# A change to a kernel

A Trainium2 kernel in raw Bass. Each change is traced through the code before it is run; then its result is given, and at the end why.

## The inputs

From the reference program:

~~~python
D_MODEL = 1024
BATCH = 1
SEQ = 256
DEPTH = 2
N_MIXERS = 4
N_CONV = (DEPTH + 3) // N_MIXERS
N_SGU = (DEPTH + 2) // N_MIXERS
N_GDN = (DEPTH + 1) // N_MIXERS
N_MLA = DEPTH // N_MIXERS
N_DENSE = (DEPTH + 1) // 2
N_MOE = DEPTH // 2
DEEPNORM_ALPHA = (2 * DEPTH) ** 0.25
DEEPNORM_BETA = (8 * DEPTH) ** -0.25
CONV_WIDTH = 31
SGU_CHUNK = 128
SGU_GROUPS = 8
SGU_HALF = 2 * D_MODEL
GDN_HEADS = 8
GDN_DK = 128
GDN_DV = 128
GDN_CONV = 4
GDN_CHUNK = 64
GDN_QKV = 2 * GDN_HEADS * GDN_DK + GDN_HEADS * GDN_DV
GDN_PROJ = GDN_QKV + GDN_HEADS * GDN_DV + 2 * GDN_HEADS
MLA_HEADS = 8
MLA_Q_RANK = 512
MLA_KV_RANK = 256
MLA_NOPE = 128
MLA_ROPE = 64
MLA_V = 128
ROPE_THETA = 10000.0
Q_BLOCK = 128
FFN_HIDDEN = 7 * D_MODEL // 2
N_EXPERTS = 8
TOP_K = 2
MOE_BLOCK = 256
kernel_name = "hybrid_conv_sgu_gdn_mla_moe_deepnorm_adaln"
~~~

The reference program's inputs, by name, type and shape:

~~~text
x: float32 [1, 256, 1024]
c: float32 [1, 1024]
positions: int32 [1, 256]
ada_w: float32 [2, 1024, 6144]
ada_b: float32 [2, 6144]
ln_g: float32 [2, 2, 1024]
ln_b: float32 [2, 2, 1024]
conv_w_in: float32 [1, 1024, 2048]
conv_dw: float32 [1, 31, 1024]
conv_dw_b: float32 [1, 1024]
conv_ln_g: float32 [1, 1024]
conv_ln_b: float32 [1, 1024]
conv_w_out: float32 [1, 1024, 1024]
sgu_w_in: float32 [1, 1024, 4096]
sgu_b_in: float32 [1, 4096]
sgu_ln_g: float32 [1, 2048]
sgu_ln_b: float32 [1, 2048]
sgu_w_s: float32 [1, 8, 128, 128]
sgu_b_s: float32 [1, 8, 128]
sgu_w_out: float32 [1, 2048, 1024]
gdn_w_in: float32 [0, 1024, 4112]
gdn_conv: float32 [0, 4, 3072]
gdn_a_log: float32 [0, 8]
gdn_dt_bias: float32 [0, 8]
gdn_norm_g: float32 [0, 128]
gdn_w_out: float32 [0, 1024, 1024]
mla_w_in: float32 [0, 1024, 832]
mla_q_norm_g: float32 [0, 512]
mla_kv_norm_g: float32 [0, 256]
mla_w_uq: float32 [0, 512, 1536]
mla_w_ukv: float32 [0, 256, 2048]
mla_w_out: float32 [0, 1024, 1024]
ffn_w_in: float32 [1, 1024, 7168]
ffn_w_out: float32 [1, 3584, 1024]
moe_router: float32 [1, 1024, 8]
moe_w_in: float32 [1, 8, 1024, 7168]
moe_w_out: float32 [1, 8, 3584, 1024]
~~~

## The kernel

This version passes the check below. Parts that the changes do not touch are left out, as marked.

~~~python
from contextlib import ExitStack
import concourse.bass as bass
from concourse import mybir
ALU = mybir.AluOpType
ACT = mybir.ActivationFunctionType
F32 = mybir.dt.float32
F32R = mybir.dt.float32r
I32 = mybir.dt.int32
U32 = mybir.dt.uint32
P = 128
BANK = 512
SLOTS = 7
UNIT = 2048
HALF = UNIT // 2
def hybrid_trunk(nc, x, c, ada_w, ada_b, ln_g, ln_b, conv_w_in, conv_dw, conv_dw_b, conv_ln_g,
                 conv_ln_b, conv_w_out, sgu_w_in, sgu_b_in, sgu_ln_g, sgu_ln_b, sgu_w_s, sgu_b_s,
                 sgu_w_out, ffn_w_in, ffn_w_out, moe_router, moe_w_in, moe_w_out, out):
    _, S, D = x.shape
    NT = S // P
    KC = D // P
    F = ffn_w_out.shape[1]
    NJ = F // BANK
    FC = F // P
    E = moe_router.shape[2]
    TAPS = conv_dw.shape[1]
    PADL = TAPS - 1
    HS = sgu_w_out.shape[1]
    HC = HS // P
    G = sgu_w_s.shape[1]
    GW = HS // G
    DEPTH = ada_w.shape[0]
    ALPHA = (2 * DEPTH) ** 0.25
    SEG = 6
    ADB = SEG * D // BANK
    XS = 32
    CAP = P + XS
    NCOL = E + 4
    INU = 4 * NJ
    OUTU = FC // 2
    FFU = INU + OUTU
    DVE_CH = 5
    DIAGS = (KC - DVE_CH) * TAPS
    assert S <= 2 * CAP and E * CAP >= S and 4 * (CAP + 1) > 2 * S
    assert NT == 2 and KC == 8 and FC % 4 == 0 and FFU % SLOTS == 0 and SEG * D // P == 48
    def in_unit(w, col, kh):
        return w.rearrange("(k p) n -> p k n", p=P)[:, 4 * kh:4 * kh + 4, col:col + BANK]
    def out_unit(w, m):
        return w.rearrange("(k p) n -> p k n", p=P)[:, 2 * m:2 * m + 2, :]
    units, ada_at, split_at = [], [], []
    def add_ada(layer, b):
        for kh in range(2):
            ada_at.append(len(units))
            units.append(("ada", len(ada_at) - 1, in_unit(ada_w[layer], b * BANK, kh)))
    def add_split(ap):
        split_at.append(len(units))
        units.append(("split", len(split_at) - 1, ap))
# ... lines 57 to 64 left out
    CONV_OUT = len(split_at)
    for m in range(KC // 2):
        add_split(out_unit(conv_w_out[0], m))
    FFN = len(split_at)
# ... lines 69 to 75 left out
    SGU = len(split_at)
# ... lines 77 to 79 left out
    SGU_OUT = len(split_at)
    for m in range(HC // 2):
        add_split(out_unit(sgu_w_out[0], m))
    MOE = len(split_at)
    MOE_AT = len(units)
    assert MOE_AT % SLOTS == 0 and MOE % 2 == 0
    with ExitStack() as ctx:
        def sem(name):
            return ctx.enter_context(nc.semaphore(name))
        def sb(name, shape, dt=F32):
            return ctx.enter_context(nc.sbuf_tensor(name, shape, dt))
# ... lines 91 to 93 left out
        xs = sb("xs", [P, NT, D])
# ... lines 95 to 102 left out
        iota = sb("iota", [P, P])
# ... lines 104 to 118 left out
        ps = ctx.enter_context(nc.psum_tensor("ps", [P, 8, BANK], F32))
        ARENA = 80
        sb("arena", [P, ARENA * 256])
        base = nc.sbuf_base - ARENA * 1024
        def at(kib, name, shape, dt=F32):
            return nc.alloc_sbuf_tensor_at(name, shape, dt, offset=int(base + kib * 1024))
# ... lines 125 to 148 left out
        hid_lo = at(52, "hid_lo", [P, FC, S], F32R)
        vv = at(24, "vv", [P, NT, HS])
        uu = at(40, "uu", [P, NT, HS])
        s_lng = at(56, "s_lng", [P, HS])
        s_lnb = at(64, "s_lnb", [P, HS])
        brow = at(72, "brow", [P, 2, BANK])
        uT_hi = at(0, "uT_hi", [P, HC, S], F32R)
        uT_lo = at(56, "uT_lo", [P, HC, S], F32R)
        acc = at(0, "acc", [P, NT, D])
        oneh = at(8, "oneh", [P, NT, P])
        ggate = at(9, "ggate", [P, NT, P])
        ggT = at(10, "ggT", [P, 2 * NT, P])
        xe32 = at(24, "xe32", [P, KC, P])
        xe_hi = at(28, "xe_hi", [P, KC, P], F32R)
        xe_lo = at(32, "xe_lo", [P, KC, P], F32R)
        eh_hi = at(36, "eh_hi", [P, FC, P], F32R)
        eh_lo = at(50, "eh_lo", [P, FC, P], F32R)
        ye = at(64, "ye", [P, D])
        e_sil = at(68, "e_sil", [P, 1, BANK])
        e_hid = at(70, "e_hid", [P, 1, BANK])
        hidx_T = at(16, "hidx_T", [P, FC, XS])
        xx = at(20, "xx", [P, KC, XS])
        ggx = at(21, "ggx", [P, NT, P])
        yex = at(72, "yex", [P, D])
        silx = at(76, "silx", [P, P])
        hidx = at(76.5, "hidx", [P, P])
        onehx = at(77, "onehx", [P, NT, XS])
        iotax = at(77.5, "iotax", [P, P])
        small_at = [12 * 1024]
        def small(name, cols, dt=F32):
            t = nc.alloc_sbuf_tensor_at(name, [P, *cols], dt, offset=base + small_at[0])
            n = 4
            for d in cols:
                n *= d
            small_at[0] += (n + 31) // 32 * 32
            assert small_at[0] <= 16 * 1024
            return t
# ... lines 186 to 199 left out
        before = small("before", [E])
# ... lines 201 to 204 left out
        XF = 8
        meta = small("meta", [XF + 1 + NCOL])
        metai = small("metai", [XF + 1 + NCOL], I32)
        landed = [sem(f"landed{i}") for i in range(SLOTS)]
        x_landed, vec_landed, misc_landed = sem("x_landed"), sem("vec_landed"), sem("misc_landed")
        rows_landed, gb_landed = sem("rows_landed"), sem("gb_landed")
        sln_landed = sem("sln_landed")
        brow_landed = [sem("brow_landed0"), sem("brow_landed1")]
        stored = sem("stored")
        consts, pool_step, ws_masked = sem("consts"), sem("pool_step"), sem("ws_masked")
        hi_ready, lo_ready, half_used = sem("hi_ready"), sem("lo_ready"), sem("half_used")
        ada_used, ada_copied, ada_sums, ada_out = sem("ada_used"), sem("ada_copied"), sem("ada_sums"), sem("ada_out")
        vec_ps, vec_out, ws_ps, ws_out = sem("vec_ps"), sem("vec_out"), sem("ws_ps"), sem("ws_out")
        csil_ready, modb_ready, iota_ready = sem("csil_ready"), sem("modb_ready"), sem("iota_ready")
        pad_zero = sem("pad_zero")
        xT_ps, h32_out, h_ready = sem("xT_ps"), sem("h32_out"), sem("h_ready")
        sig_out, glu_out, diag_ready, diag_used = sem("sig_out"), sem("glu_out"), sem("diag_ready"), sem("diag_used")
        taps_out, dconv_out = sem("taps_out"), sem("dconv_out")
        mean_ps, centred, squared, var_ps, cvar, cdev, normed, cact, y_ready = (
# ... lines 224 to 231 left out
        logit_ps, mdif, mgate, mask_ready, rank_ps, meta_ready = (
            sem(n) for n in ("logit_ps", "mdif", "mgate", "mask_ready", "rank_ps", "meta_ready"))
        pick_ready, picked_ps, xe32_out, xe_ready = (
            sem(n) for n in ("pick_ready", "picked_ps", "xe32_out", "xe_ready"))
        ggT_ps, ggT_out, ye_ready, spread_ps, acc_out = (
            sem(n) for n in ("ggT_ps", "ggT_out", "ye_ready", "spread_ps", "acc_out"))
        dve_step, dve_turn, dve_last = sem("dve_step"), sem("dve_turn"), sem("dve_last")
        SB = ((6, 7), (4, 5))
        XB = (4, 2)
        YB = (6, 0)
        def flat(t):
            return t.rearrange("p a b -> p (a b)")
        def tok(t):
            return slice(t * P, (t + 1) * P)
        def wait_landed(eng, pos):
            eng.wait_ge(landed[pos % SLOTS], 16 * (pos // SLOTS + 1))
        block = ctx.enter_context(nc.Block())
        @block.sync
        def _(sp):
            for r0, n, vec in ((0, 48, ada_b[0]), (48, 48, ada_b[1]), (96, 8, c[0]), (104, 8, conv_dw_b[0]),
                               (112, 8, conv_ln_g[0]), (120, 8, conv_ln_b[0])):
                sp.dma_start(vecs[r0:r0 + n, :], vec.rearrange("(j p) -> j p", p=P)).then_inc(vec_landed, 16)
            sp.dma_start(vecs2[0:24, :], ln_g.rearrange("l n (j p) -> (l n j) p", p=P)[0:24, :]).then_inc(vec_landed, 16)
            sp.dma_start(vecs2[24:48, :], ln_b.rearrange("l n (j p) -> (l n j) p", p=P)[0:24, :]).then_inc(vec_landed, 16)
            for pos, (kind, n, src) in enumerate(units):
                if pos >= SLOTS:
                    k0, n0, _ = units[pos - SLOTS]
                    if k0 == "ada":
                        sp.wait_ge(ada_used, n0 + 1)
                    else:
                        sp.wait_ge(lo_ready, 2 * n0 + 2)
                dst = ring[:, pos % SLOTS, :].rearrange("p (k n) -> p k n", k=src.shape[1])
                sp.dma_start(dst, src).then_inc(landed[pos % SLOTS], 16)
                if pos == 1:
                    sp.dma_start(xs[:, :, :], x[0].rearrange("(t p) d -> p t d", p=P)).then_inc(x_landed, 16)
            w_in = moe_w_in[0].rearrange("e (k p) n -> e p k n", p=P)
            w_out = moe_w_out[0].rearrange("e (k p) n -> e p k n", p=P)
            def expert(e, i):
                for u in range(FFU):
                    sp.wait_ge(half_used, i * (2 * FFU) + (2 * (MOE + u - SLOTS) + 2))
                    if u < INU:
                        j, part, kh = u // 4, (u % 4) // 2, u % 2
                        src = w_in[bass.ds(e, 1), :, 4 * kh:4 * kh + 4, part * F + j * BANK:part * F + (j + 1) * BANK]
                    else:
                        src = w_out[bass.ds(e, 1), :, 2 * (u - INU):2 * (u - INU) + 2, :]
                    k = src.shape[2]
                    src = src.rearrange("e p k n -> (e p) k n")
                    dst = ring[:, u % SLOTS, :].rearrange("p (k n) -> p k n", k=k)
                    sp.dma_start(dst, src).then_inc(landed[u % SLOTS], 16)
            with sp.Fori(0, E) as i:
                expert(i, i)
            sp.wait_ge(meta_ready, 1)
            items = sp.value_load(metai[0:1, 4:5], min_val=E, max_val=NCOL - 1)
            with sp.If(items > E):
                with sp.Fori(E, items) as i:
                    e = sp.value_load(metai[0:1, bass.ds(i - E, 1)], min_val=0, max_val=E - 1)
                    expert(e, i)
                sp.nop()
            for t in range(NT):
                sp.wait_ge(x_ready, 2 * 3 + t + 1)
                sp.dma_start(out[0, tok(t), :], xs[:, t, :]).then_inc(stored, 16)
            sp.wait_ge(stored, 16 * NT)
        @block.gpsimd
        def _(pool):
            pool.memset(ident[:, :], 0.0).then_inc(pool_step, 1)
            pool.memset(ones[:, :], 1.0).then_inc(pool_step, 1)
            pool.memset(tri[:, :], 0.0).then_inc(pool_step, 1)
            pool.memset(sel4[:, :], 0.0).then_inc(pool_step, 1)
            pool.iota(iota_i[:, :], pattern=[[1, P]], base=0, channel_multiplier=0).then_inc(pool_step, 1)
            pool.wait_ge(pool_step, 5)
            pool.affine_select(out=ident[:, :], in_=ident[:, :], compare_op=ALU.not_equal, fill=1.0, base=0,
# ... lines 303 to 319 left out
            def norm_rows(q):
                pool.wait_ge(rows_used, q)
                pool.dma_start(lng[:, :], ln_g[q // 2, q % 2].partition_broadcast(P)).then_inc(rows_landed, 16)
                pool.dma_start(lnb[:, :], ln_b[q // 2, q % 2].partition_broadcast(P)).then_inc(rows_landed, 16)
# ... lines 324 to 337 left out
        def _(pe):
            def three(o, a_hi, a_lo, b_hi, b_lo, start, stop):
                nc.tensor.matmul(o, a_hi, b_hi, start=start, stop=False)
                nc.tensor.matmul(o, a_hi, b_lo, start=False, stop=False)
                return nc.tensor.matmul(o, a_lo, b_hi, start=False, stop=stop)
            def ada_rows(n, bank):
                if n:
                    pe.wait_ge(ada_copied, n)
                for kh in range(2):
                    pos = ada_at[2 * n + kh]
                    wait_landed(pe, pos)
                    for g in range(4):
                        mm = nc.tensor.matmul(ps[32 * g:32 * g + 32, bank, :], csil[:, 4 * kh + g, :],
                                              ring[:, pos % SLOTS, g * BANK:(g + 1) * BANK],
                                              start=(kh == 0), stop=(kh == 1), skip_group_check=True)
                    mm.then_inc(ada_used, 1)
            def ada_finish(n, bank):
                b = n % ADB
                pe.wait_ge(ada_copied, n + 1)
                if b // 2 in (2, 5):
                    mm = nc.tensor.matmul(ps[:, bank, :], sel4[:, :], modrow[:, :], start=True, stop=True)
                else:
                    for j in range(4):
                        mm = nc.tensor.matmul(ps[:, bank, 4 * b + j:4 * b + j + 1], modrow[:, tok(j)],
                                              sel4[:, 0:1], start=True, stop=True)
                mm.then_inc(ada_sums, 1)
            def turn_x(q, t):
                if q:
                    pe.wait_ge(x_ready, 2 * (q - 1) + t + 1)
                for k in range(KC):
                    mm = nc.tensor.transpose(ps[:, XB[t] + k // 4, (k % 4) * P:(k % 4 + 1) * P],
                                             xs[:, t, tok(k)], ident[:, :])
                mm.then_inc(xT_ps, 1)
            def out_unit_rows(h, hb, a_hi, a_lo, kc, nt, first, last, extra=None):
                pe.wait_ge(lo_ready, h + 1)
                for t in range(nt):
                    for dh in range(2):
                        mm = three(ps[:, YB[t] + dh, :], a_hi[:, kc, tok(t)], a_lo[:, kc, tok(t)],
                                   w_hi[:, hb, dh * BANK:(dh + 1) * BANK], w_lo[:, hb, dh * BANK:(dh + 1) * BANK],
                                   first, last)
                if extra is not None:
                    mm = extra_out(extra, hb % 2, kc)
                mm.then_inc(half_used, 1)
            def in_half_rows(hb, a_hi, a_lo, k0, t, bank):
                for kk in range(2):
                    k = k0 + kk
                    mm = three(ps[:, bank + t, :], a_hi[:, k, tok(t)], a_lo[:, k, tok(t)],
                               w_hi[:, hb, kk * BANK:(kk + 1) * BANK], w_lo[:, hb, kk * BANK:(kk + 1) * BANK],
                               k == 0, k == KC - 1)
                return mm
            def in_unit_rows(h, hb, a_hi, a_lo, k0, nt, bank, extra=None):
                pe.wait_ge(lo_ready, h + 1)
                for t in range(nt):
                    mm = in_half_rows(hb, a_hi, a_lo, k0, t, bank)
                if extra is not None:
                    mm = extra_in(extra, hb % 2, k0, bank + 1)
                mm.then_inc(half_used, 1)
            def first_block(h0, q):
                for t in range(NT):
                    pe.wait_ge(h_ready, 2 * q + t + 1)
                    for s in range(4):
                        if t == 0:
                            pe.wait_ge(lo_ready, h0 + s + 1)
                        if t == 0 and s == 1:
                            turn_x(q, 1)
                        mm = in_half_rows((h0 + s) % 4, hT_hi, hT_lo, 2 * s, t, 0)
                        if t:
                            mm.then_inc(half_used, 1)
# ... lines 406 to 419 left out
            def extra_in(slot, s, k0, bank):
                for kk in range(2):
                    for g in range(4):
                        w0 = s * HALF + kk * BANK + g * P
                        mm = nc.tensor.matmul(ps[32 * g:32 * g + 32, bank, 0:P], xx[:, k0 + kk, :],
                                              ring[:, slot, w0:w0 + P], start=(k0 + kk == 0),
                                              stop=(k0 + kk == KC - 1), skip_group_check=True)
                return mm
            def extra_out(slot, s, kc):
                for g in range(4):
                    w0 = s * HALF + g * (D // 4)
                    mm = nc.tensor.matmul(ps[32 * g:32 * g + 32, 1, 0:D // 4], hidx_T[:, kc, :],
                                          ring[:, slot, w0:w0 + D // 4], start=(kc == 0), stop=(kc == FC - 1),
                                          skip_group_check=True)
                return mm
            def swiglu(h0, c0, nt, a_hi, a_lo, hid, e_hi, e_lo, after, extra=False):
                for u in range(FFU):
                    j, b_part, kh = u // 4, (u % 4) // 2, u % 2
                    if nt == NT and u < 2:
                        if u == 0:
                            first_block(h0, 1)
                    elif nt == NT and u >= FFU - 2:
                        if u == FFU - 2:
                            last_rows(h0 + (2 * FFU - 4), e_hi, e_lo, FC)
                    elif u < INU:
                        if kh == 0:
                            pe.wait_ge(hid_out if b_part else silu_out, c0 + j)
                        for s in range(2):
                            in_unit_rows(h0 + (2 * u + s), (2 * u + s) % 4, a_hi, a_lo, 4 * kh + 2 * s, nt,
                                         2 * b_part, u % SLOTS if extra else None)
                    else:
                        for s in range(2):
                            kc = 2 * (u - INU) + s
                            if kc % 4 == 0:
                                pe.wait_ge(hidT_lo, c0 + (kc // 4 + 1))
                            if u == INU and s == 0:
                                pe.wait_ge(silu_out, c0 + NJ)
                            out_unit_rows(h0 + (2 * u + s), (2 * u + s) % 4, e_hi, e_lo, kc, nt,
                                          kc == 0, kc == FC - 1, u % SLOTS if extra else None)
                    if u % 4 == 1 and 5 <= u <= INU + 1:
                        j = (u - 5) // 4
                        pe.wait_ge(hid_out, c0 + (j + 1))
                        pe.wait_ge(hidT_lo, c0 + j)
                        for t in range(nt):
                            for f in range(4):
                                mm = nc.tensor.transpose(ps[:, 4 + t, f * P:(f + 1) * P], hid[:, t, tok(f)],
                                                         ident[:, :])
                        if nt == 1:
                            mm = nc.tensor.transpose(ps[:, 5, 0:P], hidx[:, :], ident[:, :])
                        mm.then_inc(hidT_ps, 1)
                    after(u)
# ... lines 471 to 498 left out
            for i in range(8):
                blk, part, kh = i // 4, (i % 4) // 2, i % 2
                if blk and kh == 0:
                    pe.wait_ge(glu_out if part else sig_out, 1)
                for s in range(2):
                    h = 2 * i + s
                    pe.wait_ge(lo_ready, h + 1)
                    for ch in range(4):
                        for kk in range(2):
                            k = 4 * kh + 2 * s + kk
                            w = slice(kk * BANK + ch * P, kk * BANK + (ch + 1) * P)
                            mm = three(ps[:, 4 * part + ch, 0:S], w_hi[:, h % 4, w], w_lo[:, h % 4, w],
                                       hT_hi[:, k, :], hT_lo[:, k, :], k == 0, k == KC - 1)
                    mm.then_inc(half_used, 1)
            pe.wait_ge(glu_out, 2)
            for n in range(4, ADB):
# ... lines 515 to 523 left out
            for n, ch in enumerate(order):
                if n in (0, 5):
                    pe.wait_ge(taps_out, 2 if n == 0 else 5)
                if n == 2:
                    pe.wait_ge(dconv_out, KC - DVE_CH)
# ... lines 529 to 543 left out
            def ada_between(u):
                if u < INU and u % 2 and u // 2 < ADB:
                    ada_rows(ADB + u // 2, 6)
                if u < INU and u % 2 == 0 and 1 <= u // 2 <= ADB:
                    n = ADB + u // 2 - 1
                    pe.wait_ge(ada_out, n)
                    ada_finish(n, 7)
                if u == INU - 1:
                    pe.wait_ge(ada_out, 2 * ADB)
# ... lines 553 to 570 left out
            for r in range(2 * NT * 2):
                t, m = r % 2, r // 2
                pe.wait_ge(gated, NT if r else NT)
                if r >= 4:
                    pe.wait_ge(uT_lo_out, r - 3)
# ... lines 576 to 596 left out
            nc.tensor.matmul(ps[:, 7, 0:E], tri[:, :], mask[:, 0, :], start=True, stop=True)
            nc.tensor.matmul(ps[:, 7, E:2 * E], ones[:, :], mask[:, 0, :], start=True, stop=False)
            nc.tensor.matmul(ps[:, 7, E:2 * E], tri[:, :], mask[:, 1, :], start=False, stop=True)
            nc.tensor.matmul(ps[:, 7, 2 * E:3 * E], ones[:, :], mask[:, 0, :], start=True, stop=False)
            nc.tensor.matmul(ps[:, 7, 2 * E:3 * E], ones[:, :], mask[:, 1, :], start=False, stop=True)\
                .then_inc(rank_ps, 1)
            def pick():
                for k in range(KC):
                    for t in range(NT):
                        nc.tensor.matmul(ps[:, 2 * (k // 4), (k % 4) * P:(k % 4 + 1) * P],
                                         xs[:, t, tok(k)], oneh[:, t, :], start=(t == 0), stop=(t == NT - 1))
                for k in range(KC):
                    for t in range(NT):
                        mm = nc.tensor.matmul(ps[:, 3, k * XS:(k + 1) * XS], xs[:, t, tok(k)], onehx[:, t, :],
                                              start=(t == 0), stop=(t == NT - 1))
                mm.then_inc(picked_ps, 1)
            def spread(extra):
                for t in range(NT):
                    for dh in range(2):
                        cols = slice(dh * BANK, (dh + 1) * BANK)
                        mm = nc.tensor.matmul(ps[:, SB[t][dh], :], ggT[:, t, :], ye[:, cols], start=True,
                                              stop=not extra)
                        if extra:
                            mm = nc.tensor.matmul(ps[:, SB[t][dh], :], ggT[:, NT + t, :], yex[:, cols],
                                                  start=False, stop=True)
                mm.then_inc(spread_ps, 1)
            def spread_last(flag):
                with pe.If(flag > 0):
                    spread(True)
                with pe.Else():
                    spread(False)
                pe.nop()
# ... lines 629 to 662 left out
        def _(act):
            def split(pos_slot, landed_count, h, hb, first):
                if first:
                    act.wait_ge(landed[pos_slot], landed_count)
                return nc.scalar.activation(w_hi[:, hb, :], ring[:, pos_slot, (hb % 2) * HALF:(hb % 2 + 1) * HALF],
                                            ACT.Copy).then_inc(hi_ready, 1)
            def split_unit(n):
                pos = split_at[n]
                for s in range(2):
                    h = 2 * n + s
                    if h >= 4:
                        act.wait_ge(half_used, h - 3)
                    split(pos % SLOTS, 16 * (pos // SLOTS + 1), h, h % 4, s == 0)
            def ada_copy(n, bank):
                act.wait_ge(ada_used, 2 * n + 2)
                if n:
                    act.wait_ge(ada_sums, n)
                nc.scalar.activation(modrow[:, :], ps[:, bank, :], ACT.Copy).then_inc(ada_copied, 1)
            def modulate(q, gain, shift, tiles=(0, 1)):
                for t in tiles:
                    act.wait_ge(xT_ps, 2 * q + t + 1)
                    if t == 0 and q == 0:
                        act.wait_ge(ada_out, 4)
                    elif t == 0:
                        act.wait_ge(ab_ready, q)
                    for k in range(KC):
                        op = nc.scalar.activation(h32[:, k, tok(t)], ps[:, XB[t] + k // 4, (k % 4) * P:(k % 4 + 1) * P],
                                                  ACT.Identity, bias=shift[:, k:k + 1], scale=gain[:, k:k + 1])
                    op.then_inc(h32_out, 1)
            def deviation(q, t):
                act.wait_ge(var_ready, 2 * q + t + 1)
                nc.scalar.activation(dev[:, t:t + 1], var[:, t:t + 1], ACT.Sqrt).then_inc(dev_ready, 1)
            def next_stage(q, n):
                split_unit(n)
                deviation(q, 0)
                split_unit(n + 1)
                modulate(q + 1, ab[:, q, 0, :], ab[:, q, 1, :], (0,))
                deviation(q, 1)
                modulate(q + 1, ab[:, q, 0, :], ab[:, q, 1, :], (1,))
            def swiglu(h0, c0, nt, unit, sil, e_hi, after):
                for u in range(FFU):
                    unit(u)
                    if u % 4 == 3 and u < INU:
                        j = (u - 3) // 4
                        act.wait_ge(half_used, h0 + 2 * (4 * j + 2))
                        act.wait_ge(hid_out, c0 + j)
                        op = nc.scalar.activation(sil[:, 0:nt, :], ps[:, 0:nt, :], ACT.Silu)
                        if nt == 1:
                            op = nc.scalar.activation(silx[:, :], ps[:, 1, 0:P], ACT.Silu)
                        op.then_inc(silu_out, 1)
                    if u % 4 == 3 and 7 <= u <= INU + 3:
                        j = (u - 7) // 4
                        act.wait_ge(hidT_ps, c0 + (j + 1))
                        if nt == 1:
                            nc.scalar.activation(hidx_T[:, 4 * j:4 * j + 4, :],
                                                 ps[:, 5, 0:P].rearrange("p (k n) -> p k n", k=4), ACT.Copy)
                        for t in range(nt):
                            op = nc.scalar.activation(e_hi[:, 4 * j:4 * j + 4, tok(t)],
                                                      ps[:, 4 + t, :].rearrange("p (k n) -> p k n", k=4), ACT.Copy)
                        op.then_inc(hidT_hi, 1)
                    after(u)
# ... lines 724 to 739 left out
            for i in range(2, 8):
                split_unit(i)
                if i % 4 == 3:
                    blk = i // 4
                    act.wait_ge(half_used, 8 * blk + 4)
                    if blk:
                        act.wait_ge(glu_out, 1)
# ... lines 747 to 774 left out
            def ffn_unit(u):
                if u >= 2:
                    split_unit(FFN + u)
            def ada_between(u):
                if u % 2 and 0 <= (u - 3) // 2 < ADB and u >= 3:
                    ada_copy(ADB + (u - 3) // 2, 6)
            swiglu(2 * FFN, 0, NT, ffn_unit, f_sil, hid_hi, ada_between)
            next_stage(1, SGU)
            def gelu(q):
                act.wait_ge(zb_out, q + 1)
                z = vv if q < 4 else uu
                nc.scalar.activation(z[:, :, (q % 4) * BANK:(q % 4 + 1) * BANK],
                                     z[:, :, (q % 4) * BANK:(q % 4 + 1) * BANK], ACT.Gelu).then_inc(gelu_out, 1)
# ... lines 788 to 803 left out
            def moe_unit(i):
                def unit(u):
                    for s in range(2):
                        act.wait_ge(half_used, i * (2 * FFU) + (2 * (MOE + u) + s - 3))
                        split(u % SLOTS, i * (16 * FFU // SLOTS) + 16 * ((MOE_AT + u) // SLOTS + 1), None,
                              (2 * u + s) % 4, s == 0)
                return unit
            deviation(2, 0)
            modulate(3, ab[:, 2, 0, :], ab[:, 2, 1, :], (0,))
            deviation(2, 1)
            modulate(3, ab[:, 2, 0, :], ab[:, 2, 1, :], (1,))
            act.wait_ge(mdif, 1)
            nc.scalar.activation(tgate[:, :, 0:1], tdif[:, :, :], ACT.Sigmoid, scale=-1.0).then_inc(mgate, 1)
            nc.scalar.activation(tgate[:, :, 1:2], tdif[:, :, :], ACT.Sigmoid).then_inc(mgate, 1)
            def modulate_item():
                for k in range(KC):
                    op = nc.scalar.activation(xe32[:, k, :], ps[:, 2 * (k // 4), (k % 4) * P:(k % 4 + 1) * P],
                                              ACT.Identity, bias=ab[:, 2, 1, k:k + 1], scale=ab[:, 2, 0, k:k + 1])
                op.then_inc(xe32_out, 1)
            act.wait_ge(picked_ps, 1)
            modulate_item()
            act.wait_ge(meta_ready, 1)
            items = act.value_load(metai[0:1, 4:5], min_val=E, max_val=NCOL - 1)
            with act.Fori(0, items) as i:
                def between(u):
                    if u == 6:
                        act.wait_ge(ggT_ps, i + 1)
                        nc.scalar.activation(ggT[:, :, :], ps[:, 6, :].rearrange("p (t n) -> p t n", t=2 * NT),
                                             ACT.Copy).then_inc(ggT_out, 1)
                    if u == INU + 5:
                        act.wait_ge(picked_ps, i + 2)
                        modulate_item()
                swiglu(i * (2 * FFU) + 2 * MOE, i * NJ + NJ, 1, moe_unit(i), e_sil, eh_hi, between)
# ... lines 837 to 841 left out
        def _(dve):
            steps = [0]
            def link(ins):
                steps[0] += 1
                ins.then_inc(dve_step, 1)
                dve.wait_ge(dve_step, steps[0])
            def split_unit(n):
                for s in range(2):
                    h = 2 * n + s
                    dve.wait_ge(hi_ready, h + 1)
                    if h >= 4:
                        dve.wait_ge(half_used, h - 3)
                    nc.vector.tensor_tensor(w_lo[:, h % 4, :],
                                            ring[:, split_at[n] % SLOTS, s * HALF:(s + 1) * HALF],
                                            w_hi[:, h % 4, :].bitcast(F32), ALU.subtract).then_inc(lo_ready, 1)
            def ada_take(n, bank):
                layer, b = n // ADB, n % ADB
                dve.wait_ge(ada_sums, n + 1)
                if b // 2 in (2, 5):
                    row = g1row[:, :] if b // 2 == 2 else g2row[:, layer, :]
                    row = row[:, (b % 2) * BANK:(b % 2 + 1) * BANK]
                    dve.wait_ge(gb_landed, 64 if layer else 48)
                    op = nc.vector.scalar_tensor_tensor(out=row, in0=ps[:, bank, :], scalar=1.0, in1=row,
                                                        op0=ALU.add, op1=ALU.add)
# ... lines 866 to 870 left out
            def split_h(q, t):
                dve.wait_ge(h32_out, 2 * q + t + 1)
                link(nc.vector.tensor_copy(hT_hi[:, :, tok(t)], h32[:, :, tok(t)]))
                nc.vector.tensor_tensor(hT_lo[:, :, tok(t)], h32[:, :, tok(t)],
                                        hT_hi[:, :, tok(t)].bitcast(F32), ALU.subtract).then_inc(h_ready, 1)
            def merge(q, layer, sh, sc):
                link(nc.vector.tensor_tensor(ab[:, q, 0, :], lncols[:, 0, q, :], mods[:, layer, sc, :], ALU.mult))
                link(nc.vector.tensor_tensor(ab[:, q, 1, :], lncols[:, 1, q, :], mods[:, layer, sc, :], ALU.mult))
                nc.vector.tensor_tensor(ab[:, q, 1, :], ab[:, q, 1, :], mods[:, layer, sh, :], ALU.add)\
                    .then_inc(ab_ready, 1)
            def variance(t, row, width, ready):
                n = width // BANK
                for k in range(n):
                    op = nc.vector.bn_stats(stats[:, t, k, :], row[:, k * BANK:(k + 1) * BANK])
                link(op)
                link(nc.vector.bn_aggr(mv[:, t, :], stats[:, t, 0:n, :].rearrange("p a b -> p (a b)")))
                nc.vector.tensor_scalar(var[:, t:t + 1], mv[:, t, 1:2], 1e-5, None, ALU.add).then_inc(ready, 1)
            def standardise(t, row, out_row, ready, count):
                dve.wait_ge(ready, count)
                link(nc.vector.reciprocal(rstd[:, t:t + 1], dev[:, t:t + 1]))
                return nc.vector.tensor_scalar(out_row, row, mv[:, t, 0:1], rstd[:, t:t + 1], ALU.subtract, ALU.mult)
            def residual(q, t, grow):
                if t == 0:
                    dve.wait_ge(y_done, q + 1)
                else:
                    dve.wait_ge(half_used, 2 * (FFN, SGU, MOE)[q])
                ztmp = ztmp_late if q == 2 else ztmp_early
                y = ps[:, YB[t]:YB[t] + 2, :].rearrange("p a b -> p (a b)")
                link(nc.vector.tensor_tensor(ztmp[:, t, :], y, grow, ALU.mult))
                link(nc.vector.scalar_tensor_tensor(out=xs[:, t, :], in0=xs[:, t, :], scalar=ALPHA,
                                                    in1=ztmp[:, t, :], op0=ALU.mult, op1=ALU.add))
                variance(t, xs[:, t, :], D, var_ready)
            def next_stage(q, grow, n):
                residual(q, 0, grow)
                split_unit(n)
                standardise(0, xs[:, 0, :], xs[:, 0, :], dev_ready, 2 * q + 1).then_inc(x_ready, 1)
                residual(q, 1, grow)
                split_h(q + 1, 0)
                standardise(1, xs[:, 1, :], xs[:, 1, :], dev_ready, 2 * q + 2).then_inc(x_ready, 1)
                split_unit(n + 1)
                split_h(q + 1, 1)
            def gain_and_bias(q):
                dve.wait_ge(rows_landed, 32 * (q + 1))
                dve.wait_ge(xT_ps, 2 * (q + 1) + 2)
                for t in range(NT):
                    link(nc.vector.tensor_tensor(xs[:, t, :], xs[:, t, :], lng[:, :], ALU.mult))
                    op = nc.vector.tensor_tensor(xs[:, t, :], xs[:, t, :], lnb[:, :], ALU.add)
                op.then_inc(rows_used, 1)
                dve.wait_ge(rows_used, q + 1)
            def swiglu(h0, c0, nt, unit, sil, hid, e_hi, e_lo, after):
                for u in range(FFU):
                    unit(u)
                    if u % 4 == 1 and 5 <= u <= INU + 1:
                        j = (u - 5) // 4
                        dve.wait_ge(half_used, h0 + 2 * (4 * j + 4))
                        dve.wait_ge(silu_out, c0 + (j + 1))
                        dve.wait_ge(hidT_ps, c0 + j)
                        op = nc.vector.tensor_tensor(hid[:, 0:nt, :], ps[:, 2:2 + nt, :], sil[:, 0:nt, :], ALU.mult)
                        if nt == 1:
                            op = nc.vector.tensor_tensor(hidx[:, :], ps[:, 3, 0:P], silx[:, :], ALU.mult)
                        op.then_inc(hid_out, 1)
                    if u % 4 == 3 and 7 <= u <= INU + 3:
                        j = (u - 7) // 4
                        dve.wait_ge(hidT_hi, c0 + (j + 1))
                        for t in range(nt):
                            op = nc.vector.tensor_tensor(e_lo[:, 4 * j:4 * j + 4, tok(t)],
                                                         ps[:, 4 + t, :].rearrange("p (k n) -> p k n", k=4),
                                                         e_hi[:, 4 * j:4 * j + 4, tok(t)].bitcast(F32), ALU.subtract)
                        op.then_inc(hidT_lo, 1)
                    after(u)
# ... lines 941 to 965 left out
            def glu(blk):
                dve.wait_ge(sig_out, blk + 1)
                dve.wait_ge(half_used, 8 * blk + 8)
                nc.vector.tensor_tensor(ypad[:, 4 * blk:4 * blk + 4, PADL:], ps[:, 4:8, 0:S], sig[:, :, :],
                                        ALU.mult).then_inc(glu_out, 1)
# ... lines 971 to 984 left out
            def taps_done(channels):
                dve.wait_ge(dve_step, max(tap_step[ch] for ch in channels))
                nc.vector.memset(cst[:, 3, 0:1], 0.0).then_inc(taps_out, len(channels))
# ... lines 988 to 1038 left out
            def ffn_unit(u):
                if u >= 2:
                    split_unit(FFN + u)
            def ada_between(u):
                if u % 2 == 0 and u >= 4 and (u - 4) // 2 < ADB:
                    ada_take(ADB + (u - 4) // 2, 7)
                if u == 6:
                    gain_and_bias(0)
                if u == INU + 2:
                    dve.wait_ge(ada_out, 2 * ADB)
                    merge(1, 1, 0, 1)
                    merge(2, 1, 3, 4)
            swiglu(2 * FFN, 0, NT, ffn_unit, f_sil, f_hid, hid_hi, hid_lo, ada_between)
            next_stage(1, g2row[:, 0, :], SGU)
            def add_bias(q):
                dve.wait_ge(half_used, 2 * (SGU + 2 * q + 2))
                dve.wait_ge(brow_landed[q % 2], 16 * (q // 2 + 1))
                z = vv if q < 4 else uu
                for t in range(NT):
                    op = nc.vector.tensor_tensor(z[:, t, (q % 4) * BANK:(q % 4 + 1) * BANK],
                                                 ps[:, 2 * (q % 2) + t, :], brow[:, q % 2, :], ALU.add)
                op.then_inc(zb_out, 1)
# ... lines 1061 to 1092 left out
            for t in range(NT):
                residual(2, t, g1row[:, :])
                standardise(t, xs[:, t, :], xs[:, t, :], dev_ready, 4 + t + 1).then_inc(x_ready, 1)
            for a, v in ((over, 0.0), (dest, -1.0), (gcol, 0.0)):
                nc.vector.memset(a[:, :, :], v)
# ... lines 1098 to 1128 left out
            for t in range(NT):
                op = nc.vector.scalar_tensor_tensor(out=rank1[:, t, :], in0=ps[:, 7, t * E:(t + 1) * E], scalar=1.0,
                                                    in1=mask[:, t, :], op0=ALU.add, op1=ALU.mult)
            link(op)
            nc.vector.tensor_scalar(dest[:, :, 0:E], rank1[:, :, :], 1.0, None, ALU.subtract)
            link(nc.vector.tensor_copy(gcol[:, :, 0:E], gate[:, :, :]))
            def choose(item):
                for t in range(NT):
                    d = dest[:, t, item]
                    nc.vector.tensor_scalar(oneh[:, t, :], iota[:, :], d, None, ALU.is_equal)
                    op = nc.vector.tensor_scalar(ggate[:, t, :], iota[:, :], d, gcol[:, t, item],
                                                 ALU.is_equal, ALU.mult)
                    nc.vector.tensor_scalar(onehx[:, t, :], iotax[:, 0:XS], d, None, ALU.is_equal)
                    op = nc.vector.tensor_scalar(ggx[:, t, :], iotax[:, :], d, gcol[:, t, item],
                                                 ALU.is_equal, ALU.mult)
                op.then_inc(pick_ready, 1)
            def modulate_extra(step, n):
                dve.wait_ge(picked_ps, n)
                gain, shift = (ab[:, 2, v, :].unsqueeze(2).broadcast_to([P, KC, XS]) for v in range(2))
                step(nc.vector.tensor_tensor(xx[:, :, :], ps[:, 3, 0:KC * XS].rearrange("p (k n) -> p k n", k=KC), gain,
                                             ALU.mult))
                nc.vector.tensor_tensor(xx[:, :, :], xx[:, :, :], shift, ALU.add)
            def split_item(step):
                step(nc.vector.tensor_copy(xe_hi[:, :, :], xe32[:, :, :]))
                nc.vector.tensor_tensor(xe_lo[:, :, :], xe32[:, :, :], xe_hi[:, :, :].bitcast(F32), ALU.subtract)\
                    .then_inc(xe_ready, 1)
            def take_rows():
                for g in range(4):
                    q, cols = slice(32 * g, 32 * g + 32), slice(g * (D // 4), (g + 1) * (D // 4))
                    nc.vector.tensor_tensor(yex[q, cols], ps[q, 1, 0:D // 4], g2row[q, 1, cols], ALU.mult)
                nc.vector.tensor_tensor(ye[:, :], ps[:, 6:8, :].rearrange("p a b -> p (a b)"), g2row[:, 1, :],
                                        ALU.mult).then_inc(ye_ready, 1)
            def add_rows():
                for t in range(NT):
                    for dh in range(2):
                        a = acc[:, t, dh * BANK:(dh + 1) * BANK]
                        op = nc.vector.tensor_tensor(a, ps[:, SB[t][dh], :], a, ALU.add)
                op.then_inc(acc_out, 1)
# ... lines 1167 to 1176 left out
                op = nc.vector.scalar_tensor_tensor(out=oh[:, m, :], in0=before[:, :], scalar=float(m),
                                                    in1=over[:, 0, E:], op0=ALU.is_equal, op1=ALU.mult)
            link(op)
            for m in range(3):
                op = nc.vector.tensor_tensor_reduce(junk[:, 5 * m, :], oh[:, m, :], iota[:, 0:E], 1.0, 0.0, ALU.mult,
                                                    ALU.add, meta[:, m:m + 1])
            link(op)
            nc.vector.tensor_copy(metai[:, :], meta[:, :]).then_inc(meta_ready, 1)
            modulate_extra(link, 1)
            dve.wait_ge(xe32_out, 1)
            split_item(link)
            for m in range(3):
                for t in range(NT):
                    nc.vector.tensor_tensor_reduce(junk[:, 5 * m + 1 + 2 * t, :], oh[:, m, :], excess[:, t, :], 1.0,
                                                   -1.0, ALU.mult, ALU.add, dest[:, t, E + m:E + m + 1])
                    op = nc.vector.tensor_tensor_reduce(junk[:, 5 * m + 2 + 2 * t, :], oh[:, m, :], gate[:, t, :], 1.0,
                                                        0.0, ALU.mult, ALU.add, gcol[:, t, E + m:E + m + 1])
            link(op)
            dve.wait_ge(rows_landed, 96)
# ... lines 1196 to 1209 left out
            TURN = 2
            with dve.Fori(0, items) as i:
                turn = [0]
                def step(ins):
                    turn[0] += 1
                    ins.then_inc(dve_turn, 1)
                    dve.wait_ge(dve_turn, i * TURN + turn[0])
                def unit(u):
                    for s in range(2):
                        hb = (2 * u + s) % 4
                        dve.wait_ge(hi_ready, i * (2 * FFU) + (2 * (MOE + u) + s + 1))
                        dve.wait_ge(half_used, i * (2 * FFU) + (2 * (MOE + u) + s - 3))
                        nc.vector.tensor_tensor(w_lo[:, hb, :], ring[:, u % SLOTS, s * HALF:(s + 1) * HALF],
                                                w_hi[:, hb, :].bitcast(F32), ALU.subtract).then_inc(lo_ready, 1)
                def between(u):
                    if u == 0:
                        dve.wait_ge(half_used, i * (2 * FFU) + 2 * MOE)
                        take_rows()
                    if u == 3:
                        dve.wait_ge(spread_ps, i + 1)
                        add_rows()
                    if u == INU - 1:
                        dve.wait_ge(ggT_ps, i + 1)
                        choose(bass.ds(i + 1, 1))
                    if u == INU + 5:
                        modulate_extra(step, i + 2)
                        dve.wait_ge(xe32_out, i + 2)
                        split_item(step)
                swiglu(i * (2 * FFU) + 2 * MOE, i * NJ + NJ, 1, unit, e_sil, e_hid, eh_hi, eh_lo, between)
                assert turn[0] == TURN
            dve.wait_ge(half_used, items * (2 * FFU) + 2 * MOE)
            take_rows()
            dve.wait_ge(spread_ps, items + 1)
            add_rows()
            dve.wait_ge(acc_out, items + 1)
            for t in range(NT):
                variance(t, acc[:, t, :], D, var_ready)
            dve.wait_ge(rows_landed, 128)
            for t in range(NT):
                link(standardise(t, acc[:, t, :], xs[:, t, :], dev_ready, 6 + t + 1))
                link(nc.vector.tensor_tensor(xs[:, t, :], xs[:, t, :], lng[:, :], ALU.mult))
                nc.vector.tensor_tensor(xs[:, t, :], xs[:, t, :], lnb[:, :], ALU.add).then_inc(x_ready, 1)
_INS = ["x", "c", "ada_w", "ada_b", "ln_g", "ln_b", "conv_w_in", "conv_dw", "conv_dw_b", "conv_ln_g", "conv_ln_b",
        "conv_w_out", "sgu_w_in", "sgu_b_in", "sgu_ln_g", "sgu_ln_b", "sgu_w_s", "sgu_b_s", "sgu_w_out",
        "ffn_w_in", "ffn_w_out", "moe_router", "moe_w_in", "moe_w_out"]
def kernel(**inputs):
# ... lines 1256 to 1261 left out
    for name in _INS:
        a = _np.ascontiguousarray(inputs[name])
        arrays[f"in_{name}"] = a
        args.append(nc.dram_tensor(f"in_{name}", a.shape, _mybir.dt.from_np(a.dtype), kind="ExternalInput").ap())
    shape = inputs["x"].shape
    out = nc.dram_tensor("out_x", shape, _mybir.dt.float32, kind="ExternalOutput").ap()
# ... lines 1268 to 1271 left out
~~~

## The check

Each version is built for the chip and then run in the instruction-level simulator with its race detector on. The run must end, and the outputs must be finite and agree with the reference within bounds. A version can fail by a data race, a semaphore race, a deadlock, NaN or inf, wrong values, a read of memory that it has not written, or a refusal by the build. The simulator fills memory that was never written with NaN and refuses most reads of bytes that still belong to an earlier tile.

## Change 1, to the kernel above

~~~diff
--- before.py
+++ after.py
@@ -155,7 +155,7 @@
         uT_hi = at(0, "uT_hi", [P, HC, S], F32R)
         uT_lo = at(56, "uT_lo", [P, HC, S], F32R)
         acc = at(0, "acc", [P, NT, D])
-        oneh = at(8, "oneh", [P, NT, P])
+        oneh = at(22, "oneh", [P, NT, CAP])
         ggate = at(9, "ggate", [P, NT, P])
         ggT = at(10, "ggT", [P, 2 * NT, P])
         xe32 = at(24, "xe32", [P, KC, P])
@@ -172,7 +172,6 @@
         yex = at(72, "yex", [P, D])
         silx = at(76, "silx", [P, P])
         hidx = at(76.5, "hidx", [P, P])
-        onehx = at(77, "onehx", [P, NT, XS])
         iotax = at(77.5, "iotax", [P, P])
         small_at = [12 * 1024]
         def small(name, cols, dt=F32):
@@ -238,6 +237,7 @@
         dve_step, dve_turn, dve_last = sem("dve_step"), sem("dve_turn"), sem("dve_last")
         SB = ((6, 7), (4, 5))
         XB = (4, 2)
+        PB = (0, 2, 3)
         YB = (6, 0)
         def flat(t):
             return t.rearrange("p a b -> p (a b)")
@@ -266,9 +266,14 @@
                     sp.dma_start(xs[:, :, :], x[0].rearrange("(t p) d -> p t d", p=P)).then_inc(x_landed, 16)
             w_in = moe_w_in[0].rearrange("e (k p) n -> e p k n", p=P)
             w_out = moe_w_out[0].rearrange("e (k p) n -> e p k n", p=P)
-            def expert(e, i):
+            def expert(e, i, wholly):
                 for u in range(FFU):
-                    sp.wait_ge(half_used, i * (2 * FFU) + (2 * (MOE + u - SLOTS) + 2))
+                    h = 2 * (MOE + u - SLOTS) + 2
+                    if wholly is None:
+                        sp.wait_ge(half_used, i * (2 * FFU) + h)
+                    else:
+                        sp.wait_ge(lo_ready, i * (2 * FFU) + h)
+                        sp.wait_ge(half_used, (i * (2 * FFU) + wholly[u >= SLOTS]) + (h - 4))
                     if u < INU:
                         j, part, kh = u // 4, (u % 4) // 2, u % 2
                         src = w_in[bass.ds(e, 1), :, 4 * kh:4 * kh + 4, part * F + j * BANK:part * F + (j + 1) * BANK]
@@ -278,14 +283,18 @@
                     src = src.rearrange("e p k n -> (e p) k n")
                     dst = ring[:, u % SLOTS, :].rearrange("p (k n) -> p k n", k=k)
                     sp.dma_start(dst, src).then_inc(landed[u % SLOTS], 16)
-            with sp.Fori(0, E) as i:
-                expert(i, i)
+            def freed(i):
+                return [sp.value_load(metai[0:1, bass.ds(i + (XF + v), 1)], min_val=0, max_val=1) * 4
+                        for v in range(2)]
+            expert(0, 0, None)
             sp.wait_ge(meta_ready, 1)
+            with sp.Fori(1, E) as i:
+                expert(i, i, freed(i))
             items = sp.value_load(metai[0:1, 4:5], min_val=E, max_val=NCOL - 1)
             with sp.If(items > E):
                 with sp.Fori(E, items) as i:
                     e = sp.value_load(metai[0:1, bass.ds(i - E, 1)], min_val=0, max_val=E - 1)
-                    expert(e, i)
+                    expert(e, i, freed(i))
                 sp.nop()
             for t in range(NT):
                 sp.wait_ge(x_ready, 2 * 3 + t + 1)
@@ -603,12 +612,8 @@
             def pick():
                 for k in range(KC):
                     for t in range(NT):
-                        nc.tensor.matmul(ps[:, 2 * (k // 4), (k % 4) * P:(k % 4 + 1) * P],
-                                         xs[:, t, tok(k)], oneh[:, t, :], start=(t == 0), stop=(t == NT - 1))
-                for k in range(KC):
-                    for t in range(NT):
-                        mm = nc.tensor.matmul(ps[:, 3, k * XS:(k + 1) * XS], xs[:, t, tok(k)], onehx[:, t, :],
-                                              start=(t == 0), stop=(t == NT - 1))
+                        mm = nc.tensor.matmul(ps[:, PB[k // 3], (k % 3) * CAP:(k % 3 + 1) * CAP],
+                                              xs[:, t, tok(k)], oneh[:, t, :], start=(t == 0), stop=(t == NT - 1))
                 mm.then_inc(picked_ps, 1)
             def spread(extra):
                 for t in range(NT):
@@ -817,7 +822,7 @@
             nc.scalar.activation(tgate[:, :, 1:2], tdif[:, :, :], ACT.Sigmoid).then_inc(mgate, 1)
             def modulate_item():
                 for k in range(KC):
-                    op = nc.scalar.activation(xe32[:, k, :], ps[:, 2 * (k // 4), (k % 4) * P:(k % 4 + 1) * P],
+                    op = nc.scalar.activation(xe32[:, k, :], ps[:, PB[k // 3], (k % 3) * CAP:(k % 3) * CAP + P],
                                               ACT.Identity, bias=ab[:, 2, 1, k:k + 1], scale=ab[:, 2, 0, k:k + 1])
                 op.then_inc(xe32_out, 1)
             act.wait_ge(picked_ps, 1)
@@ -1135,18 +1140,21 @@
             def choose(item):
                 for t in range(NT):
                     d = dest[:, t, item]
-                    nc.vector.tensor_scalar(oneh[:, t, :], iota[:, :], d, None, ALU.is_equal)
+                    nc.vector.tensor_scalar(oneh[:, t, 0:P], iota[:, :], d, None, ALU.is_equal)
                     op = nc.vector.tensor_scalar(ggate[:, t, :], iota[:, :], d, gcol[:, t, item],
                                                  ALU.is_equal, ALU.mult)
-                    nc.vector.tensor_scalar(onehx[:, t, :], iotax[:, 0:XS], d, None, ALU.is_equal)
+                    nc.vector.tensor_scalar(oneh[:, t, P:CAP], iotax[:, 0:XS], d, None, ALU.is_equal)
                     op = nc.vector.tensor_scalar(ggx[:, t, :], iotax[:, :], d, gcol[:, t, item],
                                                  ALU.is_equal, ALU.mult)
                 op.then_inc(pick_ready, 1)
             def modulate_extra(step, n):
                 dve.wait_ge(picked_ps, n)
                 gain, shift = (ab[:, 2, v, :].unsqueeze(2).broadcast_to([P, KC, XS]) for v in range(2))
-                step(nc.vector.tensor_tensor(xx[:, :, :], ps[:, 3, 0:KC * XS].rearrange("p (k n) -> p k n", k=KC), gain,
-                                             ALU.mult))
+                for b in range(3):
+                    k = slice(3 * b, min(3 * b + 3, KC))
+                    picked = ps[:, PB[b], 0:(k.stop - k.start) * CAP].rearrange("p (k n) -> p k n", n=CAP)
+                    op = nc.vector.tensor_tensor(xx[:, k, :], picked[:, :, P:CAP], gain[:, k, :], ALU.mult)
+                step(op)
                 nc.vector.tensor_tensor(xx[:, :, :], xx[:, :, :], shift, ALU.add)
             def split_item(step):
                 step(nc.vector.tensor_copy(xe_hi[:, :, :], xe32[:, :, :]))
~~~

### Trace

1. The diff, in order.
   - `oneh` moves from 8 KiB to 22 KiB and grows from `[P, NT, P]` to `[P, NT, CAP]`, with CAP = 160. `onehx` is removed.
   - `PB = (0, 2, 3)` names three PSUM banks.
   - SP `expert` gains `wholly`. Ring release becomes `lo_ready` plus `half_used`, the latter offset by a value from `metai`.
   - `expert(0, 0, None)` is peeled off. `meta_ready` is awaited before `Fori(1, E)`, and `freed(i)` loads two flags.
   - `pick` becomes one matmul group per k, 160 columns wide, in banks 0, 2, 3.
   - ACT `modulate_item` reads the first 128 columns of each 160-column block.
   - DVE `choose` writes `oneh` in two pieces.
   - DVE `modulate_extra` reads columns 128 to 159 of each block, from banks 0, 2, 3.

2. Space for `oneh`. It takes 2·160·4 = 1280 bytes, so 22.00 to 23.25 KiB. Printed neighbours: `hidx_T` takes 28·32·4 = 3584 bytes (16 to 19.5), `xx` 20 to 21, `ggx` 21 to 22, `xe32` starts at 24. No printed MoE tile overlaps. Arena tiles in lines 125 to 148 are left out; an earlier one may cover 22 KiB. The first writer is `choose`, which also first writes `ggx` at 21 KiB, after DVE has read the rank results of `rank_ps`. The printed lines show no live tile there.

3. Are all of `oneh`'s bytes written before `pick` reads them? `oneh[:, t, 0:P]` comes from `iota` and `oneh[:, t, P:CAP]` from `iotax[:, 0:XS]`, 32 columns, for t = 0 and 1. The increment of `pick_ready` sits on the last `ggx` write, behind both pieces on the same Vector queue; the skill page for PSUM calls that queue strict FIFO. All 160 columns exist.

4. PSUM geometry of `pick`. k = 0,1,2 go to bank 0 at columns 0, 160, 320; k = 3,4,5 to bank 2; k = 6,7 to bank 3. The largest end is 480, within 512. Each k runs t = 0 with start and t = 1 with stop before the next k begins, so a later start clears only bits of finished groups. The set of banks written is the old one {0, 2, 3}.

5. Shapes in `modulate_extra`. b = 0: k = 0:3, 480 columns viewed as 3×160, slice 128:160, giving `[P, 3, 32]`; `gain[:, k, :]` has the same shape. b = 2: k = 6:8, 320 columns, `[P, 2, 32]`. Each instruction has one PSUM input and one SBUF input, which is legal. `step(op)` is called once, so the turn count stays at 2 with the add unlinked and `split_item` giving the second; `assert turn[0] == TURN` holds.

6. Ring release in SP. For item 1, u = 0: h = 2(MOE−7)+2, plus 84 for the item, so `lo_ready >= 2·MOE + 72`. Unit 35 of item 0 last filled slot 0, and its second half raises `lo_ready` to 2(MOE+35)+2 = 2·MOE+72. That matches. For u = 7: 84 + 2·MOE + 2, which is unit 0 of item 1. For u = 41: unit 34 of the same item. DVE awaits `hi_ready` before each lo part, so ACT's read is over too.

7. PE reads the ring directly only in `extra_in` and `extra_out`. With a flag of 1, `wholly` is 4 and the wait is the full `half_used` value h. With 0 it is h−4, which the DVE's own wait already implies. `u >= SLOTS` selects v = 1 for the current item, otherwise v = 0 for the previous one. Indices run from XF+1 to XF+NCOL, inside XF+1+NCOL columns. The writer of the flags and PE's use of them are in left-out lines (1167 to 1176 and 629 to 662), so nothing is concluded from those.

8. Can the earlier `meta_ready` wait hang? `expert(0, 0, None)` finishes on `half_used` up to 2(MOE+34)+2, reached when PE consumes unit 34 of item 0. Item 0 needs only units 0 to 41, all issued there. DVE raises `meta_ready` before its item loop. No printed cycle appears.

9. Who reads the picked banks, and when? ACT: `act.wait_ge(picked_ps, 1)`, then `modulate_item()` reads banks 0, 2, 3. DVE: `modulate_extra(link, 1)` begins with `dve.wait_ge(picked_ps, n)` and reads banks 0, 2, 3. Only afterwards comes `dve.wait_ge(xe32_out, 1)`. Before the change ACT read banks 0 and 2 while DVE read bank 3 alone.

10. Does anything order the two reads now? DVE's wait on `xe32_out` follows its three reads, so it orders only `split_item`. ACT waits on nothing from DVE between `picked_ps` and its eight activations, apart from older events. Both engines are released by the same increment and both start at bank 0, all 128 partitions. In the loop at `u == INU + 5` the same pair recurs, both waiting for `picked_ps` i + 2.

11. Do two reads count? Their columns differ, 0:128 against 128:160 of a block, but the Trainium skill's PSUM page states that two engines on one bank and quadrant collide even at disjoint columns, ScalarE read against VectorE read included, with wrong data possible. Elsewhere the printed code keeps such pairs apart: `hidT_hi` orders ACT before DVE on bank 4, and silu reads bank 0 and 1 while DVE's product reads 2 and 3.

12. Later overwrites: PE's next use of banks 0, 2, 3 is expected behind `xe_ready`, which DVE raises after both readers; PE's wait on it lies in left-out lines.

13. Weighing. Space, column ranges, step counts and ring counts close. The remaining fault is the unordered ACT and DVE read of banks 0, 2 and 3 directly after `picked_ps`, first met in the prologue before item 0. It needs the detector to count read against read as a bank conflict, which is the chief uncertainty. The forecast is a PSUM bank conflict.

Verdict before the run: it fails with a data race (chance of passing: 42 in 100).

### Result

The version failed with a data race.

~~~text
PsumBankConflict: PSUM bank conflict (core 0): Activation READ(ps) and the earlier DVE READ(ps) both use PSUM bank 0, partitions 0-31, and nothing orders them: the earlier instruction is DVE instruction #581 and engine Activation is only synchronized with DVE instructions through #562.
Prior Instruction I-9727 : DVE TensorTensor wait:S[picked_ps]>=1 out=[dt.float32@xx_94_set:[[256, 128], [1, 96]]] in=[dt.float32@ps_set+128:[[4096, 128], [160, 3], [1, 32]], dt.float32@ab_set+32:[[48, 128], [1, 3], [0, 32]]] op=AluOpType.mult 
Current Instruction I-7961 : ACT Activation wait:S[picked_ps]>=1 out=[dt.float32@xe32_85_set:[[1024, 128], [1, 128]]] in=[dt.float32@ps_set:[[4096, 128], [1, 128]], dt.float32@ab_set+40:[[48, 128], [1, 1]], dt.float32@ab_set+32:[[48, 128], [1, 1]], 0] func=ActivationFunctionType.Identity 
~~~

## Trying a fix

Step 10 found this: the ACT read I-7961 and DVE read I-9727 share `ps` bank 0, both released by `picked_ps` >= 1. ACT knows DVE only through #562, not #581. `modulate_extra` needs `xe32_out` before its reads; inside the helper, one wait covers prologue and loop.

~~~diff
--- before.py
+++ after.py
@@ -1150,4 +1150,5 @@
             def modulate_extra(step, n):
                 dve.wait_ge(picked_ps, n)
+                dve.wait_ge(xe32_out, n)
                 gain, shift = (ab[:, 2, v, :].unsqueeze(2).broadcast_to([P, KC, XS]) for v in range(2))
                 for b in range(3):
~~~

The last activation of `modulate_item` raises `xe32_out` to 1 in the prologue and to i + 2 in the loop, so DVE reads banks 0, 2 and 3 after ACT. ACT awaits nothing from those reads, so no cycle appears, and `TURN` stays 2. The chief risk is a second fault behind this one: the `freed` flags and PE's waits rest on left-out lines. That leaves a pass likely but not sure. Chance of passing: 77 in 100.

The patched version passed the check.

The run confirms that ordering DVE's reads after ACT's eight activations clears the conflict, and that no second fault shows in the simulator; the patched version was not run on a chip. The patch cures the fault in prologue and loop and keeps the whole change. It gives up any overlap of the two engines' reads. The helper's `picked_ps` wait and the two later `xe32_out` waits are now redundant.

## Why change 1 failed

The deciding rule comes from the message and from the Trainium skill's PSUM page: two engines on one bank and quadrant collide, ScalarE read with VectorE read and disjoint columns included. By that page a chip would be harmed when the reads overlap in time: an error status and mostly wrong data (not run). Before the change the banks themselves kept the two apart: ACT read banks 0 and 2, DVE bank 3 alone.

The trace in hindsight. The forecast was right. Steps 9 to 11 decided it. One figure in step 7 is off: `Fori(E, items)` ends before `items`, which is at most NCOL − 1, so with v = 1 the highest flag index loaded is XF+NCOL−1, not XF+NCOL; the step's conclusion that the indices stay inside still holds. Its first sentence is also too wide: `ada_rows` reads `ring` directly as well, as PE's moving operand. Those are the ada units, which SP frees on `ada_used`; among the printed lines of the item loop only `extra_in` and `extra_out` read it directly. The result settles step 13's doubt, since the checker does count read against read. Steps 2, 7 and 12 left points to unprinted lines: older arena tiles near 22 KiB, the writer of the flags, PE's wait on `xe_ready`. The first result alone does not settle them; the patched version keeps the placement of `oneh`, the `freed` flags, the peeled item and SP's plain pair of waits, and it passed, so in the simulator they held there.

To carry over. When a change makes two engines access the same PSUM bank in the same 32-partition quadrant, check that one engine's accesses are ordered behind the other's, in either direction, even if both only read and their columns are disjoint.
